# A change to a kernel

A Trainium2 kernel in raw Bass. Each change is traced through the code before it is run; then its result is given, and at the end why.

## The inputs

From the reference program:

~~~python
D_MODEL = 1024
BATCH = 1
SEQ = 512
DEPTH = 2
GRID_W = 64
CTX_LEN = 256
MIX_W = D_MODEL
DA_HEAD_DIM = 64
DA_W = MIX_W // 2
DA_HEADS = DA_W // (2 * DA_HEAD_DIM)
FN_W = MIX_W - DA_W
FN_GROUPS = 4
FN_GW = FN_W // FN_GROUPS
Q_BLOCK = 128
ROPE_THETA = 10000.0
ROPE_AXIS_DIM = DA_HEAD_DIM // 2
HY_FILTER_EMB = 33
HY_FILTER_HIDDEN = 64
HY_DECAY_TARGET = 1e-2
HY_FAST_DECAY = 0.3
HY_SLOW_DECAY = 1.5
FFN_HIDDEN = ((8 * D_MODEL // 3 + 127) // 128) * 128
N_MOD = 6
LN_EPS = 1e-5
F32 = jnp.float32
N_MIXERS = 2
N_HEADS = 8
HEAD_DIM = D_MODEL // N_HEADS
CHUNK = 64
N_GROUPS = 4
EXPERTS_PER_GROUP = 8
N_EXPERTS = N_GROUPS * EXPERTS_PER_GROUP
TOP_K = 2
D_EXPERT = D_MODEL // 2
MOE_BLOCK = 128
EPS = 1e-6
_drawn_inputs = setup_inputs
def setup_inputs(seed=0):
    out = dict(first_inputs(seed))
    for name, value in second_inputs(seed + 1).items():
        if name != "x":
            out[name + "_2"] = value
    return out
def setup_inputs(seed=0):
    import zlib
    import numpy as np
    out = dict(_drawn_inputs(seed))
    spreads = {}
    factors = {'ffn_conv_b': 3.782,
     'da_lam_q2': 2.94,
     'da_subln_g': 8.0,
     'hy_conv_b': 3.182,
     'hy_f_b1': 3.11,
     'hy_f_freq': 4.501,
     'ctx_2': 3.297,
     'c_ctx_2': 4.459,
     'onorm_a_2': 3.862}
    for name, (base, spread) in spreads.items():
        noise = np.random.default_rng([zlib.crc32(name.encode()), seed]).standard_normal(out[name].shape)
        drawn = base * np.exp(spread * noise) if base else spread * noise
        out[name] = jnp.asarray(drawn.astype(out[name].dtype))
    for name, factor in factors.items():
        out[name] = (out[name] * factor).astype(out[name].dtype)
    return out
~~~

## The kernel

This version passes the check below. Parts that the changes do not touch are left out, as marked.

~~~python
import math
from contextlib import ExitStack
import numpy as np
import concourse.bass as bass
from concourse import mybir
F32 = mybir.dt.float32
F32R = mybir.dt.float32r
I32 = mybir.dt.int32
U32 = mybir.dt.uint32
ALU = mybir.AluOpType
ACT = mybir.ActivationFunctionType
AX = mybir.AxisListType
ds = bass.ds
P = 128
D = 1024
KD = D // P
T = 512
# ... lines 18 to 21 left out
ALPHA = (2 * DEPTH) ** 0.25
# ... lines 23 to 25 left out
NT = T // P
NTC = TC // P
NTA = NT + NTC
KEYS = TC + T
SLOTS = 4
SLOT = KD * 512
EXPERTS, GROUPS, PER_GROUP = 32, 4, 8
BLOCKS = 2 * T // P + EXPERTS
# ... lines 34 to 111 left out
class Core:
    def __init__(self, nc, d, stack):
# ... lines 114 to 119 left out
        self.ps = stack.enter_context(nc.psum_tensor("psum", [P, 8, 512], F32))
        self.kept = {}
        self.stage_end = self.sem("stage_end")
# ... lines 123 to 130 left out
    def shared(self, name, n):
        if name not in self.kept:
            self.kept[name] = [self.sem(name), 0]
        s, base = self.kept[name]
        self.kept[name][1] += n
        return s, base
# ... lines 137 to 142 left out
    def view(self, at, *dims):
        n = int(np.prod(dims))
        v = self.columns(at, n)
        if len(dims) == 1:
            return v
        names = "abcde"[:len(dims)]
        return v.rearrange(f"p ({' '.join(names)}) -> p {' '.join(names)}", **dict(zip(names[:-1], dims[:-1])))
# ... lines 150 to 155 left out
    def const(self, name):
        a, n = _CONST_COLS[name]
        return self.columns(CONST0 + a, n)
# ... lines 159 to 179 left out
    def load_slab(self, sp, n):
        if n >= SLOTS:
            sp.wait_ge(self.slab_out[n % SLOTS], n // SLOTS)
# ... lines 183 to 202 left out
    def __init__(self, core):
        self.c = core
    def tensor(self, pe): pass
    def scalar(self, act): pass
# ... lines 207 to 209 left out
class Load(Stage):
    def __init__(self, core):
        super().__init__(core)
        self.loaded, _ = core.shared("loaded", 64)
    def scalar(self, act):
        c, d = self.c, self.c.d
        act.dma_start(c.view(CONST0, NCONST), d["const"]).then_inc(self.loaded, 16)
        act.dma_start(c.view(PAR0, NPAR), d["vectors"]).then_inc(self.loaded, 16)
        act.wait_ge(self.loaded, 32)
        act.dma_start(c.x, d["x_t"].rearrange("(k p) t -> p k t", p=P)).then_inc(self.loaded, 16)
        act.dma_start(c.hc, d["ctx_t"].rearrange("(k p) t -> p k t", p=P)).then_inc(self.loaded, 16)
        a, _ = PAR["c"]
        v = c.view(PAR0 + a, 32)
        act.activation(v, v, ACT.Silu)
class Loaded(Stage):
    def scalar(self, act):
        act.wait_ge(self.c.shared("loaded", 0)[0], 64)
class LoadContext(Stage):
    def __init__(self, core):
        super().__init__(core)
        self.loaded, self.base = core.shared("loaded", 16)
    def scalar(self, act):
        act.dma_start(self.c.hc, self.c.d["ctx2_t"].rearrange("(k p) t -> p k t", p=P)).then_inc(self.loaded, 16)
        act.wait_ge(self.loaded, self.base + 16)
class Modulation(Stage):
    def __init__(self, core, layer, w, bias, cond, cond_ctx, acc=None, slabs=(0, 12)):
        super().__init__(core)
        self.layer, self.bias, self.w = layer, bias, w
        self.acc = W0 if acc is None else acc
        self.first, self.slabs = slabs[0], slabs[1] - slabs[0]
        self.jobs = [[(cond, 4 * s)] + ([(cond_ctx, 48 + 4 * s)] if cond_ctx and s < 4 else []) for s in range(*slabs)]
        self.n = []
        if acc is None:
            for s in range(self.slabs):
                self.add_slab()
        self.summed, self.base = core.shared("mod_summed", self.before(self.slabs))
        self.turned, _ = core.shared("mod_turned", self.before(self.slabs))
# ... lines 247 to 249 left out
    def before(self, s):
        return sum(len(x) for x in self.jobs[:s])
    def vector_slab(self, dve, s):
# ... lines 253 to 257 left out
        for i, (cond, _) in enumerate(self.jobs[s]):
            if q + i >= 4:
                dve.wait_ge(self.turned, self.base + q + i - 3)
# ... lines 261 to 271 left out
    def tensor_slab(self, pe, s):
        c = self.c
        q = self.before(s)
        for i, (_, col) in enumerate(self.jobs[s]):
# ... lines 276 to 279 left out
            ins.then_inc(self.turned, 1)
    def finish(self, dve):
        c = self.c
        dve.wait_ge(self.turned, self.base + self.before(self.slabs))
# ... lines 284 to 302 left out
    def __init__(self, core, layer, gain, what):
        super().__init__(core)
        self.args = layer, gain, what
# ... lines 306 to 309 left out
class Norm(Stage):
    def __init__(self, core, src, dst, tokens, centre, scale, shift, scratch=None, after=None):
        super().__init__(core)
        self.scratch = W0 if scratch is None else scratch
        self.src, self.dst, self.t, self.centre = src, dst, tokens, centre
        self.scale, self.shift = scale, shift
        self.after, self.next = after, None
# ... lines 317 to 324 left out
        self.tiles, self.tiles0 = core.shared("x_tile", KD)
# ... lines 326 to 330 left out
    def wait_tile(self, eng, k):
        if self.after:
            eng.wait_ge(self.tiles, self.after.tiles0 + k + 1)
# ... lines 334 to 340 left out
        ins = pe.matmul(self.c.ps[:, 0, 0:self.t], self.c.const("one_over_d"), self.src[:, k, :],
                        start=(k == 0), stop=(k == KD - 1))
# ... lines 343 to 346 left out
        ins = pe.matmul(self.c.ps[:, self.bank, 0:self.t], self.c.const("one_over_d"),
                        self.c.view(self.scratch + 512 * k, self.t), start=(k == 0), stop=(k == KD - 1))
# ... lines 349 to 381 left out
    def square(self, act, k):
# ... lines 383 to 385 left out
        act.activation(self.c.view(self.scratch + 512 * k, self.t), src[:, k, :], ACT.Square).then_inc(self.act, 1)
    def scalar(self, act):
# ... lines 388 to 399 left out
        for k in range(KD):
# ... lines 401 to 406 left out
            ins.then_inc(self.tiles, 1)
            if self.next:
                act.wait_ge(self.tiles, self.tiles0 + k + 1)
                self.next.parts.lift(act, self.part(k))
    leads = False
# ... lines 412 to 418 left out
        ins = pe.matmul(out, c.rounded(w), c.rounded(x), start=(start and i == 0), stop=(stop and i == 2))
    return ins
class Parts:
    def __init__(self, core, src, src_high, count, units):
        self.c = core
        self.src = [(v[:, k, :], h[:, k, :]) for v, h in zip(src, src_high) for k in range(KD)]
        self.units = units
        self.raised, self.raised0 = core.shared("parts_raised", len(self.src))
        self.cut, self.cut0 = core.shared("parts_cut", len(self.src) + 1)
        self.made, self.made0 = core.shared("parts_high", count)
        self.low, self.low0 = core.shared("parts_low", count - 1)
# ... lines 430 to 477 left out
    return [core.view(at + KD * P * u, KD, P) for u in range(n)]
class Project(Stage):
# ... lines 480 to 486 stand in the diff
        self.parts = Parts(core, [src], [core.view(room, KD, T)], KD, unit_ring(core, room + KD * T, UNITS))
    def unit(self, m):
        return self.c.slot(self.n[m // 4], KD, 512)[:, :, P * (m % 4):P * (m % 4) + P]
    def tensor(self, pe):
        c = self.c
        for m in range(KD):
# ... lines 493 to 495 left out
            if m >= self.norm.behind:
                self.norm.early(pe, m - self.norm.behind)
        for m in range(KD - self.norm.behind, KD):
# ... lines 499 to 504 stand in the diff
            self.parts.lift(act, k)
        self.parts.make_high(act, 2, self.unit(2), None, 0)
        for m in range(UNITS, KD):
            if m == 4:
                c.arrived(act, self.n[1])
            self.parts.make_high(act, m, self.unit(m), self.full, self.base + m - UNITS + 1)
            if not self.norm.centre and m > UNITS:
                self.norm.square(act, m - UNITS - 1)
    def vector(self, dve):
# ... lines 514 to 522 left out
        for m in range(KD):
# ... lines 524 to 526 left out
            dve.scalar_tensor_tensor(out=c.x[:, m, :], in0=c.ps[:, m, :], scalar=self.gate(m),
                                     in1=c.x[:, m, :], op0=ALU.mult, op1=ALU.add).then_inc(self.tiles, 1)
# ... lines 529 to 555 left out
        self.tiles = [("q", m) for m in range(4)] + [("k", m) for m in range(4)] + [("kc", m) for m in range(4)]
        self.tiles += [("f", m) for m in range(4)] + [("v", t) for t in range(NTA)]
        self.full, self.base = core.shared("tile_full", len(self.tiles))
# ... lines 559 to 618 left out
    def scalar(self, act):
        c = self.c
        act.dma_start(c.view(A_ROPE, 2 * T), c.d["rope"]).then_inc(self.table, 16)
        lam_in = c.shared("att_lam_in", 64)[0]
        for i, n in enumerate(("da_lam_q1", "da_lam_k1", "da_lam_q2", "da_lam_k2")):
            act.dma_start(c.view(A_SMALL, 4)[0:64, i:i + 1], c.d[n].rearrange("a (p b) -> (a p) b", b=1)).then_inc(lam_in, 16)
        for u in range(2, 16):
            if u in (4, 8, 12):
                c.arrived(act, self.n["qkfv"[u // 4]])
            if u >= 4:
                act.wait_ge(self.full, self.base + (u - 4 if u < 8 else u) + 1)
            high(c, act, self.unit_high(u), self.unit(u)).then_inc(self.parts.made, 1)
# ... lines 631 to 664 left out
class Attention(Stage):
# ... lines 666 to 707 left out
    def exponentials(self, act, i):
        act.wait_ge(self.negmax, i + 1)
        if i >= 2:
            act.wait_ge(self.turned, i - 1)
# ... lines 712 to 733 left out
    def tensor(self, pe):
# ... lines 735 to 743 left out
        for i in range(self.TILES):
# ... lines 745 to 753 left out
            ins.then_inc(self.turned, 1)
# ... lines 755 to 761 left out
    def scalar(self, act):
# ... lines 763 to 769 left out
        for i in range(self.TILES):
# ... lines 771 to 773 left out
            act.wait_ge(self.turned, i + 1)
# ... lines 775 to 779 left out
            act.activation(self.raw[:, i, :], c.ps[:, 7, 256:256 + P], ACT.Copy).then_inc(self.kept, 1)
# ... lines 781 to 808 left out
    def turn(self, pe):
        for h in range(HEADS):
# ... lines 811 to 813 left out
            ins.then_inc(self.turned, 1)
    def finish(self, dve):
        for h in range(HEADS):
            dve.wait_ge(self.turned, self.TILES + h + 1)
            dve.tensor_scalar(self.c.view(A_MIX + T * h, T), self.c.ps[:, h, :], self.gain, None, ALU.mult)
class FourierMix(Stage):
    def __init__(self, core, attention):
        super().__init__(core)
        self.attention = attention
        self.full, self.free, self.done = (core.sem("fm_" + n) for n in ("full", "free", "done"))
        self.cs, self.l = attention.cs, attention.l
        self.ab = core.view(A_K, NT, 4, 256)
# ... lines 826 to 881 left out
        self.tiles = [(s, q) for s in range(NF // 2) for q in range(4)]
# ... lines 883 to 959 left out
class FfnOut(Stage):
    def __init__(self, core, i, gate):
        super().__init__(core)
        self.gate, self.leads = gate, False
        self.tiles, self.tiles0 = core.shared("x_tile", KD)
        w = core.d["ffn_w_out"][i]
        self.n = [core.slab(row_slab(w, 512 * s, min(512 * s + 512, FFN))) for s in range(6)]
        self.full, self.base = core.shared("tile_full", KD)
        self.cut, self.cut0 = core.shared("parts_cut", NF)
        self.low, self.low0 = core.shared("parts_low", NF)
        self.made, self.made0 = core.shared("parts_high", NF)
        self.free, self.free0 = core.shared("parts_free", NF - 1)
        self.raised, self.raised0 = core.shared("parts_raised", NF)
# ... lines 973 to 995 left out
    def scalar(self, act):
        c = self.c
        for kt in range(NF):
            if kt % 4 == 0:
                c.arrived(act, self.n[kt // 4])
            if kt >= UNITS:
                act.wait_ge(self.free, self.free0 + kt - UNITS + 1)
            high(c, act, self.row_high(kt), self.row(kt)).then_inc(self.made, 1)
            high(c, act, self.src_high(kt), self.src(kt)).then_inc(self.raised, 1)
    def vector(self, dve):
# ... lines 1006 to 1013 left out
        for m in range(KD):
            dve.wait_ge(self.full, self.base + m + 1)
            dve.scalar_tensor_tensor(out=c.x[:, m, :], in0=c.ps[:, m, :], scalar=self.gate(m),
                                     in1=c.x[:, m, :], op0=ALU.mult, op1=ALU.add).then_inc(self.tiles, 1)
Y_K = W0
Y_TAB = Y_K + 2 * NT * D
Y_HF = Y_TAB + 2 * NT * T
# ... lines 1021 to 1049 left out
        core.hy_norm = core.view(ADA0 + 256 - 16, KD)
# ... lines 1051 to 1200 left out
    def scalar(self, act):
        c = self.c
        for j, m in enumerate(self.order):
            act.wait_ge(self.full, self.full0 + j + 1)
            if j + 2 < 24:
                if (j + 2) % 4 == 0:
                    c.arrived(act, self.n[(j + 2) // 4])
                self.parts.make_high(act, j + 2, self.unit(j + 2), None, 0)
            if 10 <= j < 16:
                act.wait_ge(self.conv, self.conv0 + j - 1)
            act.activation(self.dst(j), c.ps[:, j % 7, :], ACT.Identity, scale=c.par("hy_conv_w1", m),
                           bias=c.par("hy_conv_b", m)).then_inc(self.centre, 1)
# ... lines 1213 to 1229 left out
class HyenaConv(Stage):
    def __init__(self, core):
        super().__init__(core)
        (self.table, self.turned, self.turned_out, self.spec, self.prod, self.y, self.y_out) = (
            core.sem("hyc_" + n) for n in ("table", "turned", "turned_out", "spec", "prod", "y", "y_out"))
        self.v, self.x0 = core.view(Y_HB, KD, T), core.view(Y_HF, KD, T)
        self.vt = core.view(Y_VT, NT, D)
        self.tab = core.view(Y_TAB, 2, NT, T)
        self.k = core.view(Y_K, 2, NT, D)
        core.mix = self.x0
    def scalar(self, act):
        act.dma_start(self.tab, self.c.d["hy_fwd"].rearrange("p (a k n) -> p a k n", a=2, k=NT)).then_inc(self.table, 16)
        act.wait_ge(self.prod, 8)
        act.dma_start(self.tab, self.c.d["hy_back"].rearrange("p (a k n) -> p a k n", a=2, k=NT)).then_inc(self.table, 16)
    def tensor(self, pe):
        c = self.c
        for i in range(8):
            t, half = i // 2, i % 2
            if i >= 4:
                pe.wait_ge(self.turned_out, i - 3)
# ... lines 1250 to 1252 left out
            ins.then_inc(self.turned, 1)
        pe.wait_ge(self.turned_out, 8)
# ... lines 1255 to 1273 left out
    def vector(self, dve):
        c = self.c
        for i in range(8):
            t, half = i // 2, i % 2
            dve.wait_ge(self.turned, i + 1)
            dve.tensor_copy(self.vt[:, t, 512 * half:512 * half + 512], c.ps[:, i % 4, :]).then_inc(self.turned_out, 1)
# ... lines 1280 to 1306 left out
B_END = B_Y + KD * T
class ShortConv(Stage):
    def __init__(self, core):
        super().__init__(core)
        w = core.d["w_in_b_2"][0]
        self.order = [m for part in (1, 2, 0) for m in range(8 * part, 8 * part + 8)]
        self.n = [core.slab(k_slab(w, P * self.order[4 * s], P * self.order[4 * s] + 512)) for s in range(6)]
        self.full, self.full0 = core.shared("tile_full", 24)
        self.free, self.free0 = core.shared("tile_used", 24)
        self.parts = Parts(core, [core.h], [core.view(B_END, KD, T)], 24, unit_ring(core, B_END + KD * T, UNITS))
# ... lines 1317 to 1336 left out
    def scalar(self, act):
        c = self.c
        self.parts.make_high(act, 2, self.unit(2), None, 0)
        for j in range(UNITS, 24):
            if j % 4 == 0:
                c.arrived(act, self.n[j // 4])
            self.parts.make_high(act, j, self.unit(j), self.full, self.full0 + j - UNITS + 1)
# ... lines 1344 to 1400 left out
class DeltaGates(Stage):
    def __init__(self, core):
        super().__init__(core)
        self.n = core.slab(k_slab(core.d["w_in_a_2"][0], 4 * D, 4 * D + 32))
        (self.rows, self.full, self.sigmoid, self.shifted, self.soft, self.gate, self.summed) = (
            core.sem("gate_" + n) for n in ("rows", "full", "sigmoid", "shifted", "soft", "gate", "summed"))
        v = core.view
        self.g, self.beta, self.gcum = v(G_G, NTA, 16), v(G_BETA, NTA, 16), v(G_GC, NTA, 16)
        self.t1, self.t2 = v(G_T1, NTA, 16), v(G_T2, NTA, 16)
        self.alog, self.dt = v(G_ROW, 16), v(G_ROW + 16, 16)
    def tensor(self, pe):
# ... lines 1412 to 1422 left out
        pe.matmul(c.ps[:, 2, 0:96], c.const("cum_b"), c.view(G_G, 96), start=True, stop=True).then_inc(self.summed, 1)
# ... lines 1424 to 1457 left out
class DeltaHeads(Stage):
# ... lines 1459 to 1478 left out
        core.mix = v(G_MIX, KD, T)
        self.before = len(core.slabs)
# ... lines 1481 to 1501 left out
    def pool_head(self, pool, h):
# ... lines 1503 to 1514 left out
        def mask(l):
            m = self.c.view(G_MASK + P * (7 * l + 1), P).unsqueeze(1).to_broadcast([P, NTA, P])
            self.wait(pool, h, "tt", l + 1)
            pool.sem_inc(self.settled, 1)
# ... lines 1519 to 1521 left out
        pool.sem_inc(self.settled, 1)
# ... lines 1523 to 1529 left out
        self.wait(pool, h, "turned_out", 2)
        pool.sem_inc(self.settled, 1)
# ... lines 1532 to 1553 left out
    def sync(self, sp):
# ... lines 1555 to 1557 left out
        if self.before >= SLOTS:
            sp.wait_ge(c.slab_out[slot], self.before // SLOTS)
# ... lines 1560 to 1564 left out
        with sp.Fori(0, DHEADS - 1) as h:
            self.wait(sp, h, "full", 6)
            load(h + 1)
        self.wait(sp, DHEADS - 1, "full", 6)
# ... lines 1569 to 1590 left out
    def scalar(self, act):
        for part in range(4):
            self.weight_high(act, 0, part)
        for x_high, x, _ in self.src.values():
            for k in range(KD):
                high(self.c, act, x_high[:, k, :], x[:, k, :]).then_inc(self.raised, 1)
        for i in range(6):
            self.evacuate(act, 0, i)
        self.squares(act, 0)
        self.roots(act, 0, 6, slice(0, NTA + NT))
        self.keep_keys(act, 0)
        with act.Fori(0, DHEADS - 1) as h:
            self.scalar_head(act, h, True)
        self.scalar_head(act, DHEADS - 1, False)
    def project(self, pe, h, i, ks):
# ... lines 1606 to 1620 left out
    def lengths(self, pe, h, squares, roots):
        c, ident = self.c, self.c.const("ident")
# ... lines 1623 to 1630 left out
        self.wait(pe, h, "turned_out", 1)
# ... lines 1632 to 1635 left out
    def turn_values(self, pe, h):
# ... lines 1637 to 1640 left out
        ins.then_inc(self.s["turned"], 1)
    def turn_keys(self, pe, h):
# ... lines 1643 to 1645 left out
        ins.then_inc(self.s["turned"], 1)
    def keep_values(self, dve, h):
        self.wait(dve, h, "turned", 1)
        dve.tensor_copy(self.vt.rearrange("p t n -> p (t n)"), self.c.pair(4, KEYS)).then_inc(self.s["turned_out"], 1)
    def keep_keys(self, act, h):
        self.wait(act, h, "turned", 2)
        act.activation(self.kt.rearrange("p t n -> p (t n)"), self.c.pair(6, KEYS), ACT.Copy).then_inc(self.s["turned_out"], 1)
# ... lines 1653 to 1680 left out
    def roots(self, act, sums, bank, cols):
        act.wait_ge(self.s["sumsq"], sums + 1)
# ... lines 1683 to 1688 left out
    def unit(self, dve, sums, std):
        c = self.c
        self.invert(dve, std, slice(0, NTA + NT))
        dve.wait_ge(self.s["sumsq"], sums + 2)
# ... lines 1693 to 1695 left out
    def tensor_head(self, pe, h, more):
        c, s = self.c, self.s
        ident = c.const("ident")
# ... lines 1699 to 1711 left out
        self.wait(pe, h, "turned_out", 2)
# ... lines 1713 to 1724 left out
        def place(l):
            self.wait(pe, h, "tt", l + 1)
# ... lines 1727 to 1740 left out
        def update(v, l):
            TT, A = self.lane(l, L_TT, NTA, P), self.lane(l, L_A, NTA, P)
            self.wait(pe, h, "a_out", 2 * l + 1 if v == 1 else 4 * v - 3 + l)
            for t in range(NTA):
# ... lines 1745 to 1747 left out
                ins = pe.matmul(c.pair(4 * l + 2, KEYS)[:, cols], A[:, t, :], TT[:, t, :], start=False, stop=True,
                                skip_group_check=True)
# ... lines 1750 to 1806 left out
        for t in range(NT):
            ins = pe.matmul(c.ps[:, 2, P * t:P * t + P], self.root[:, NTA + NT + t:NTA + NT + t + 1].to_broadcast([P, P]),
                            ident, start=True, stop=True)
# ... lines 1810 to 1817 left out
    def scalar_head(self, act, h, more):
# ... lines 1819 to 1835 left out
        def keep_masked(v, l):
            self.wait(act, h, "a", 2 * v - 1 + l)
            act.activation(self.lane(l, L_A, KEYS), c.pair(4 * l, KEYS), ACT.Copy).then_inc(s["a_out"], 1)
        def keep_update(v, l):
# ... lines 1840 to 1843 left out
            act.activation(self.lane(l, L_TT, KEYS), c.pair(4 * l + 2, KEYS), ACT.Copy).then_inc(s["a_out"], 1)
# ... lines 1845 to 1854 left out
        for i in range(2 * NTA):
            l = i % 2
            self.wait(act, h, "vn", i + 1)
            act.activation(self.st(l, 2), c.ps[:, 2 * l, P:2 * P], ACT.Copy).then_inc(s["vn_out"], 1)
# ... lines 1859 to 1865 left out
        act.activation(self.o, c.ps[:, 1, :], ACT.Copy).then_inc(s["vn_out"], 1)
# ... lines 1867 to 1874 left out
    def vector_head(self, dve, h, more):
# ... lines 1876 to 1888 left out
        ident = c.const("ident").unsqueeze(1).to_broadcast([P, NTA, P])
# ... lines 1890 to 1899 left out
        def first(l):
# ... lines 1901 to 1907 left out
            dve.drain().then_inc(s["tt"], 1)
# ... lines 1909 to 1974 left out
        dve.scalar_tensor_tensor(out=c.view(G_MIX, KD * T)[:, ds(h * T, T)], in0=self.o, scalar=c.par("onorm_a"),
                                 in1=self.z_now, op0=ALU.mult, op1=ALU.mult)
# ... lines 1977 to 1984 stand in the diff
M_IDX = M_KEEP + 112
M_GI = M_KEEP + 200
M_SLOT = W0
M_HI = M_SLOT + 2 * SLOT
M_S = M_HI + 2 * SLOT
# ... lines 1990 to 1992 left out
M_G = HC0
M_GT = H0
# ... lines 1995 to 2015 stand in the diff
            a = at[0]
            at[0] += int(np.prod(dims))
            return v(a, *dims)
        self.new = new
        self.lg = new(NT, 36)
# ... lines 2021 to 2040 stand in the diff
        act.wait_ge(self.placed, self.base["placed"] + 16 * 8)
        act.dma_start(c.view(M_IDX, BLOCKS + 2, 2).bitcast(I32), c.d["table"].rearrange("(b p) c -> p b c", p=P))\
            .then_inc(self.back, 16)
# ... lines 2044 to 2049 stand in the diff
        pool.memset(self.padv, PAD)
        pool.memset(c.view(M_G, 2, D), 0.0)
        if self.i == 0:
            pool.memset(c.view(M_Y, 2, D), 0.0)
        pool.drain().then_inc(self.vals_done, 1)
        pool.wait_ge(self.vals_done, self.base["vals_done"] + 1)
        pool.dma_start(c.d["table"].rearrange("(p b) c -> p (b c)", p=P), self.padv).then_inc(self.filled, 16)
        pool.wait_ge(self.filled, self.base["filled"] + 16)
        pool.wait_ge(self.dest_done, self.base["dest_done"] + 1)
        for k in range(2):
            for t in range(NT):
                pool.indirect_dma_start(c.d["table"], bass.IndirectOffsetOnAxis(ap=self.dest[:, k, t:t + 1], axis=0),
                                        self.vals[:, k, t, :], None).then_inc(self.placed, 16)
        pool.wait_ge(self.placed, self.base["placed"] + 16 * 8)
# ... lines 2064 to 2073 stand in the diff
            if i >= 4:
                pe.wait_ge(self.turned_out, self.base["turned_out"] + i - 3)
            for m in range(4):
# ... lines 2077 to 2088 stand in the diff
        iota = c.const("iota")
        def row(v, n, m):
            return v.unsqueeze(1).to_broadcast([P, n, m])
        def col(v, m):
            return v.unsqueeze(2).to_broadcast([P, v.shape[1], m])
        def tt(out, a, b, op):
            dve.tensor_tensor(out, a, b, op)
            dve.drain()
# ... lines 2097 to 2105 left out
        def first_max(e, n):
            top, idx, hot = new(NT), new(NT), new(NT, n)
            reduce(top, e, ALU.max)
            tt(hot, e, col(top, n), ALU.is_ge)
            ts(hot, hot, -100.0, 100.0, ALU.mult, ALU.add)
            tt(hot, hot, row(iota[:, 0:n], NT, n), ALU.add)
            reduce(idx, hot, ALU.min)
# ... lines 2113 to 2126 stand in the diff
        dve.reciprocal(sg, sg)
        dve.drain()
        tt(group_w, top, sg, ALU.mult)
        pick, le, m8 = new(NT, GROUPS, PER_GROUP), new(NT, PER_GROUP), new(NT)
        for t in range(NT):
            dve.tensor_tensor(pick[:, t], self.lg[:, t, GROUPS:36].rearrange("p (g e) -> p g e", g=GROUPS),
# ... lines 2133 to 2142 left out
        tt(self.e8, self.e8, h1, ALU.add)
        e2, i2, h2 = first_max(self.e8, PER_GROUP)
        den = new(NT)
        tt(den, e1, e2, ALU.add)
        dve.reciprocal(den, den)
        dve.drain()
        tt(den, den, group_w, ALU.mult)
        wt = c.view(M_WT, NT, 2)
        tt(wt[:, :, 0], den, e1, ALU.mult)
        tt(wt[:, :, 1], den, e2, ALU.mult)
        for k, idx in enumerate((i1, i2)):
            eid = new(NT)
            dve.scalar_tensor_tensor(out=eid, in0=gi, scalar=float(PER_GROUP), in1=idx, op0=ALU.mult, op1=ALU.add)
# ... lines 2156 to 2166 stand in the diff
            ts(part, cnt, float(P * b), None, ALU.is_gt)
            tt(nb, nb, part, ALU.add)
        dve.tensor_tensor_scan(ends, c.const("ones")[:, 0:EXPERTS], nb, 0.0, ALU.mult, ALU.add)
        dve.drain()
        tt(part, ends, nb, ALU.subtract)
        ts(part, part, float(P), None, ALU.mult)
        tt(base, base, row(part, NT, EXPERTS), ALU.add)
        for k in range(2):
            tt(self.hot[:, k], self.hot[:, k], base, ALU.mult)
# ... lines 2176 to 2183 stand in the diff
        even = new(BLOCKS // 2)
        ts(even, iota[:, 0:BLOCKS:2], ends[:, EXPERTS - 1:EXPERTS], None, ALU.is_lt)
# ... lines 2186 to 2197 stand in the diff
        self.scatter = [core.shared(f"expert_scatter{b}", 0)[0] for b in range(2)]
        (self.clear, self.turned, self.gt_high, self.gt, self.silu, self.prod, self.hturned, self.ht_high, self.ht,
         self.y_out, self.gidx, self.sidx, self.settled, self.made, self.low, self.multiplied) = (
            core.shared("expert_" + n, 0)[0] for n in ("clear", "turned", "gt_high", "gt", "silu", "prod",
                "hturned", "ht_high", "ht", "y_out", "gidx", "sidx", "settled", "made", "low", "multiplied"))
        v = core.view
        self.g, self.y_sb = v(M_G, 2, D), v(M_Y, 2, D)
        self.gt_hi, self.gt_lo = v(M_GT, KD, P), v(M_GT + D, KD, P)
        self.s_sb, self.hh = v(M_S, 512), v(M_HH, 512)
        self.ht_hi, self.ht_lo = v(M_HT, 4, P), v(M_HT + 512, 4, P)
        self.plan = v(M_PLAN + 48 * i, BLOCKS + 1).bitcast(I32)
        self.plan_first = v(M_PLAN, BLOCKS + 1).bitcast(I32)
        self.idx = v(M_IDX, BLOCKS + 2, 2).bitcast(I32)
# ... lines 2211 to 2214 left out
    def steps(self, eng):
        more = eng.value_load(self.plan[0:1, BLOCKS:BLOCKS + 1], min_val=3, max_val=BLOCKS // 2 - 1)
        if self.i == 0:
            return 0, more
        first = eng.value_load(self.plan_first[0:1, BLOCKS:BLOCKS + 1], min_val=3, max_val=BLOCKS // 2 - 1)
# ... lines 2220 to 2222 left out
    def unit_high(self, o, u):
        at = (6 * (o + self.i) + u) % self.DEEP
        return self.c.view(M_HI + SLOT // 2 * at, SLOT // 2)
# ... lines 2226 to 2228 left out
    def wait_units(self, eng, i, o, u):
        eng.wait_ge(self.multiplied, self.units(i, o, u, self.ROOM))
# ... lines 2231 to 2237 stand in the diff
            s = 3 * (o % 2) + j
            if not fresh:
                self.wait_units(sp, i, o - 2 + j // 2, (1, 3, 5)[j])
            if after:
                sp.wait_ge(after, 16 * i + 16)
# ... lines 2243 to 2248 stand in the diff
        load(0, first, 0, 2, True)
        load(0, first, 2, 0)
        load(0, first, 2, 1)
        load(0, first, 1, 2, True)
        with sp.Fori(0, more - 1) as step:
# ... lines 2254 to 2265 left out
    def settle(self, pool):
        pool.sem_inc(self.settled, 1)
# ... lines 2268 to 2275 left out
    def scatter_rows(self, pool, b):
        pool.indirect_dma_start(self.c.d["pair_rows"],
                                bass.IndirectOffsetOnAxis(ap=self.si[:, b:b + 1].bitcast(U32), axis=0),
                                self.y_sb[:, b, :], None,
                                bounds_check=2 * T - 1, oob_is_err=False).then_inc(self.scatter[b], 16)
    def scatter_block(self, pool, step, i, o):
# ... lines 2282 to 2288 left out
        self.scatter_rows(pool, b)
    def gpsimd(self, pool):
        if self.i == 0:
            pool.memset(self.si, PAD)
# ... lines 2293 to 2301 stand in the diff
            self.settle(pool)
# ... lines 2303 to 2308 stand in the diff
        with pool.Fori(0, more - 1) as step:
            i = first + step
# ... lines 2311 to 2320 left out
    def tensor(self, pe):
        c = self.c
        ident = c.const("ident")
        first, more = self.steps(pe)
        if self.i == 0:
            for s in (self.silu, self.prod, self.hturned, self.y_out):
                pe.sem_inc(s, 1)
            pe.sem_inc(self.multiplied, self.ROOM)
        def turn(i, o):
            b = o % 2
            pe.wait_ge(self.gather[b], 16 * i + (16 * (o // 2) + 16))
            for half in range(2):
# ... lines 2333 to 2335 left out
                ins.then_inc(self.turned, 1)
# ... lines 2337 to 2350 left out
        def result(i, o):
            pe.wait_ge(self.ht, 2 * i + o)
# ... lines 2353 to 2389 left out
    def scalar(self, act):
        c = self.c
        first, more = self.steps(act)
        def make_high(i, o, u):
# ... lines 2394 to 2398 left out
            act.activation(c.rounded(self.unit_high(o, u)), self.unit_raw(o, u), ACT.Copy).then_inc(self.made, 1)
# ... lines 2400 to 2403 left out
        def gt(i, o):
            for half in range(2):
                act.wait_ge(self.turned, 4 * i + (2 * o + half + 1))
                act.activation(c.rounded(self.gt_hi[:, 4 * half:4 * half + 4, :].rearrange("p k n -> p (k n)")),
                               c.ps[:, half, :], ACT.Copy).then_inc(self.gt_high, 1)
        def ht(i, o):
            act.wait_ge(self.hturned, 2 * i + (o + 2))
            act.activation(c.rounded(self.ht_hi.rearrange("p k n -> p (k n)")), c.ps[:, 4, :], ACT.Copy).then_inc(self.ht_high, 1)
        def result(i, o):
            self.wait_units(act, i, o, 5)
            self.wait_sent(act, i, o - 1)
            act.activation(self.y_sb[:, (o - 1) % 2, 512:D], c.ps[:, 6, :], ACT.Copy).then_inc(self.y_out, 1)
# ... lines 2416 to 2451 left out
    def vector(self, dve):
# ... lines 2453 to 2467 left out
        def ht(i, o):
            dve.wait_ge(self.ht_high, 2 * i + (o + 1))
            hi, lo = (v.rearrange("p k n -> p (k n)") for v in (self.ht_hi, self.ht_lo))
            dve.tensor_tensor(c.rounded(lo), c.ps[:, 4, :], c.rounded(hi), ALU.subtract).then_inc(self.ht, 1)
# ... lines 2472 to 2511 left out
class Combine(Stage):
    def __init__(self, core, i, gate):
        super().__init__(core)
        self.i, self.gate, self.leads = i, gate, False
        self.tiles, self.tiles0 = core.shared("x_tile", KD)
        self.rows, self.rows0 = core.shared("combine_rows", 16 * NT)
        self.sum, self.sum0 = core.shared("combine_sum", NT)
        self.turned, self.turned0 = core.shared("combine_turned", KD)
        self.y = core.view(W0, NT, 2, D)
    def scalar(self, act):
        rows = self.c.d["pair_rows"].rearrange("(k t p) n -> p t k n", k=2, t=NT)
        for t in range(NT):
            act.dma_start(self.y[:, t], rows[:, t]).then_inc(self.rows, 16)
    def vector(self, dve):
# ... lines 2526 to 2533 left out
        for m in range(KD):
            dve.wait_ge(self.turned, self.turned0 + m + 1)
            dve.scalar_tensor_tensor(out=c.x[:, m, :], in0=c.ps[:, m, :], scalar=self.gate(m), in1=c.x[:, m, :],
                                     op0=ALU.mult, op1=ALU.add).then_inc(self.tiles, 1)
    def tensor(self, pe):
        c = self.c
        pe.wait_ge(self.sum, self.sum0 + NT)
        for m in range(KD):
            for t in range(NT):
                ins = pe.transpose(c.ps[:, m, P * t:P * t + P], self.y[:, t, 0, P * m:P * m + P], c.const("ident"))
            ins.then_inc(self.turned, 1)
class Store(Stage):
    def __init__(self, core):
        super().__init__(core)
        self.stored, self.base = core.shared("loaded", 16)
    def scalar(self, act):
        act.dma_start(self.c.d["out"].rearrange("(k p) t -> p k t", p=P), self.c.h).then_inc(self.stored, 16)
        act.wait_ge(self.stored, self.base + 16)
def stages(core):
    c, d = core, core.d
    out = []
    def add(s, joined=False):
        s.joined, s.index = joined, len(out)
        s.number = sum(not q.joined for q in out)
        out.append(s)
        return s
    def g(layer, what):
        return lambda m: c.ada(layer, what, m)
# ... lines 2562 to 2564 left out
    for i in range(2):
# ... lines 2566 to 2570 left out
        before = add(Norm(c, c.x, c.h, T, True, g(i, 1), g(i, 0), scratch=Y_HF if i else W0), joined=True)
# ... lines 2572 to 2583 left out
        project = add(Project(c, w, mix, g(i, 2), ALPHA, room=W0), joined=True)
        norm = project.norm = add(Norm(c, c.x, c.x, T, True, p(f"ln1_g{i}"), p(f"ln1_b{i}"), after=project), joined=True)
        norm = add(Norm(c, c.x, c.h, T, True, g(i, 4), g(i, 3), after=norm), joined=True)
# ... lines 2587 to 2594 left out
    for i in range(2):
        l = 2 + i
        if i == 0:
            add(Gains(c, l, f"norm_mix{i}", 1), joined=True)
            add(Gains(c, l, f"norm_ffn{i}", 4), joined=True)
            add(Gains(c, l, "norm_mix0", 7), joined=True)
            add(LoadContext(c))
            add(Norm(c, c.hc, c.hc, TC, False, g(l, 7), g(l, 6)), joined=True)
            add(Norm(c, c.x, c.h, T, False, g(l, 1), g(l, 0)))
# ... lines 2604 to 2606 left out
        else:
            add(Gains(c, l, f"norm_mix{i}", 1), joined=True)
            add(Gains(c, l, f"norm_ffn{i}", 4), joined=True)
            norm = add(Norm(c, c.x, c.h, T, False, g(l, 1), g(l, 0), scratch=B_END + 7 * D, after=combine), joined=True)
            mixer = add(ShortConv(c))
            norm.follow(mixer, True)
# ... lines 2613 to 2621 stand in the diff
    add(Norm(c, c.x, c.h, T, False, p("final_norm"), None, scratch=B_END + 7 * D, after=combine))
    add(Store(c))
    return out
def build(nc, d):
    with ExitStack() as stack:
        core = Core(nc, d, stack)
        plan = stages(core)
        block = stack.enter_context(nc.Block())
        def meet(eng, s):
            if not s.joined:
                eng.drain().then_inc(core.stage_end, 1)
                eng.wait_ge(core.stage_end, 4 * (s.number + 1))
        @block.sync
        def _(sp):
            n = 0
            for s in plan:
# ... lines 2638 to 2642 left out
                if isinstance(s, Experts):
# ... lines 2644 to 2647 left out
                    sp.wait_ge(core.stage_end, 4 * (s.number + 1))
                    combine = plan[s.index + 1]
                    sp.wait_ge(combine.rows, combine.rows0 + 16 * NT)
# ... lines 2651 to 2719 left out
~~~

## The check

Each version is built for the chip and then run in the instruction-level simulator with its race detector on. The run must end, and the outputs must be finite and agree with the reference within bounds. A version can fail by a data race, a semaphore race, a deadlock, NaN or inf, wrong values, a read of memory that it has not written, or a refusal by the build. The simulator fills memory that was never written with NaN and refuses most reads of bytes that still belong to an earlier tile.

## Change 1, to the kernel above

~~~diff
--- before.py
+++ after.py
@@ -480,7 +480,7 @@
     def __init__(self, core, w, src, gate, keep, room):
         super().__init__(core)
         self.gate, self.keep = gate, keep
-        self.norm, self.leads = None, True
+        self.norm, self.leads, self.route = None, True, None
         self.tiles, self.tiles0 = core.shared("x_tile", KD)
         self.n = [core.slab(k_slab(w, 512 * s, 512 * s + 512)) for s in range(2)]
         self.full, self.base = core.shared("tile_full", KD)
@@ -499,6 +499,8 @@
             self.norm.early(pe, m)
     def scalar(self, act):
         c = self.c
+        if self.route:
+            self.route.fetch(act)
         c.arrived(act, self.n[0])
         self.parts.open_high(act, self.unit(0), self.unit(1))
         for k in range(KD):
@@ -1977,8 +1979,8 @@
         self.end(dve, h)
 R_HT = W0
 R_W = R_HT + NT * D
-R_SM = R_W + KD * 36
-R_END = R_SM + 3600
+R_SM = R_W
+R_END = R_SM + 4000
 M_KEEP = W0 + WORK - 256
 M_WT = M_KEEP
 M_PLAN = M_KEEP + 8
@@ -1995,21 +1997,21 @@
 PAD = 1 << 20
 TABLE = (BLOCKS + 2) * P
 class Route(Stage):
-    def __init__(self, core, i):
+    def __init__(self, core, i, norm):
         super().__init__(core)
-        self.i = i
-        self.per = {"w": 32, "turned": 8, "turned_out": 8, "stored": 16, "logits": 1, "gsub": 1, "gexp": 1,
+        self.i, self.norm = i, norm
+        self.per = {"w": 32, "turned": 8, "turned_out": 8, "stored": 16, "logits": 2, "rowed": 1, "gsub": 1, "gexp": 1,
                     "esub": 1, "eexp": 1, "rank": 1, "filled": 16, "placed": 128, "back": 16,
-                    "hot_done": 1, "dest_done": 1, "vals_done": 1}
+                    "hot_done": 1, "dest_done": 1, "vals_done": 1, "planned": 1}
         self.base = {}
         for n, k in self.per.items():
             self.base[n] = core.shared("route_" + n, k)[1]
         (self.w, self.turned, self.turned_out, self.stored, self.logits, self.gsub, self.gexp, self.esub,
          self.eexp, self.rank, self.filled, self.placed, self.back, self.hot_done, self.dest_done,
-         self.vals_done) = (
+         self.vals_done, self.rowed, self.planned) = (
             core.shared("route_" + n, 0)[0] for n in ("w", "turned", "turned_out", "stored", "logits",
                 "gsub", "gexp", "esub", "eexp", "rank", "filled", "placed", "back", "hot_done",
-                "dest_done", "vals_done"))
+                "dest_done", "vals_done", "rowed", "planned"))
         v = core.view
         at = [R_SM]
         def new(*dims):
@@ -2021,20 +2023,32 @@
         self.eg, self.e8 = new(NT, GROUPS), new(NT, PER_GROUP)
         self.hot = new(2, NT, EXPERTS)
         self.both = new(NT, EXPERTS)
+        self.sums = new(NT + 1, EXPERTS)
         self.destf = new(2, NT)
         self.dest = new(2, NT).bitcast(U32)
         self.vals = new(2, NT, 2).bitcast(I32)
         self.padv = new(2 * (BLOCKS + 2)).bitcast(I32)
         self.ht = v(R_HT, NT, D)
-        self.rw = v(R_W, KD, 36)
-    def scalar(self, act):
-        c, d = self.c, self.c.d
+        self.rw = v(M_G, KD, 36)
+        self.lg_rows = v(M_HI, T)
+    def fetch(self, act):
+        d = self.c.d
         act.dma_start(self.rw[:, :, 0:GROUPS], d["router_g_2"][self.i].rearrange("(k p) n -> p k n", p=P)).then_inc(self.w, 16)
         act.dma_start(self.rw[:, :, GROUPS:36], d["router_e_2"][self.i].rearrange("(k p) n -> p k n", p=P)).then_inc(self.w, 16)
+    def keep_rows(self, act, i):
+        act.wait_ge(self.turned, self.base["turned"] + i + 1)
+        act.activation(self.ht[:, i // 2, 512 * (i % 2):512 * (i % 2) + 512], self.c.ps[:, i % 4, :], ACT.Copy)\
+            .then_inc(self.turned_out, 1)
+    def scalar(self, act):
+        c = self.c
         act.wait_ge(self.gsub, self.base["gsub"] + 1)
         act.activation(self.eg, self.eg, ACT.Exp).then_inc(self.gexp, 1)
+        for i in range(4):
+            self.keep_rows(act, i)
         act.wait_ge(self.esub, self.base["esub"] + 1)
         act.activation(self.e8, self.e8, ACT.Exp).then_inc(self.eexp, 1)
+        for i in range(4, 8):
+            self.keep_rows(act, i)
         act.wait_ge(self.turned_out, self.base["turned_out"] + 8)
         act.dma_start(c.d["h_rows"].rearrange("(t p) n -> p t n", p=P), self.ht).then_inc(self.stored, 16)
         act.wait_ge(self.stored, self.base["stored"] + 16)
@@ -2044,6 +2058,8 @@
         act.wait_ge(self.back, self.base["back"] + 16)
     def gpsimd(self, pool):
         c = self.c
+        pool.wait_ge(self.logits, self.base["logits"] + 1)
+        pool.sem_inc(c.shared("expert_settled", 0)[0], 1)
         for k in range(2):
             for j in range(2):
                 pool.iota(self.vals[:, k, :, j], [[P, NT]], base=T * k * j, channel_multiplier=1)
@@ -2064,10 +2080,14 @@
     def tensor(self, pe):
         c = self.c
         pe.wait_ge(self.w, self.base["w"] + 32)
+        for k in range(KD):
+            pe.wait_ge(self.norm.tiles, self.norm.tiles0 + k + 1)
+            ins = pe.matmul(c.ps[0:36, 6, :], self.rw[:, k, :], c.h[:, k, :], start=(k == 0), stop=(k == KD - 1))
+        ins.then_inc(self.logits, 1)
+        pe.wait_ge(self.rowed, self.base["rowed"] + 1)
         for t in range(NT):
-            for k in range(KD):
-                ins = pe.matmul(c.ps[:, 6, 36 * t:36 * t + 36], c.h[:, k, P * t:P * t + P], self.rw[:, k, :],
-                                start=(k == 0), stop=(k == KD - 1))
+            ins = pe.transpose(c.ps[:, 7, 36 * t:36 * t + 36], self.lg_rows[0:36, P * t:P * t + P],
+                               c.const("ident")[0:36, 0:36])
         ins.then_inc(self.logits, 1)
         for i in range(8):
             t, half = i // 2, i % 2
@@ -2077,12 +2097,10 @@
                 ins = pe.transpose(c.ps[:, i % 4, P * m:P * m + P], c.h[:, 4 * half + m, P * t:P * t + P], c.const("ident"))
             ins.then_inc(self.turned, 1)
         pe.wait_ge(self.hot_done, self.base["hot_done"] + 1)
-        for t in range(NT):
-            for b in range(t + 1):
-                pe.matmul(c.ps[:, 7, 32 * t:32 * t + 32], c.const("before" if b == t else "ones"), self.both[:, b, :],
-                          start=(b == 0), stop=(b == t))
-        for t in range(NT):
-            ins = pe.matmul(c.ps[:, 7, 128:160], c.const("ones"), self.both[:, t, :], start=(t == 0), stop=(t == NT - 1))
+        pe.matmul(c.ps[:, 5, 0:32 * (NT + 1)], c.const("ones"), self.sums.rearrange("p t e -> p (t e)"),
+                  start=True, stop=False, skip_group_check=True)
+        ins = pe.matmul(c.ps[:, 5, 0:32 * NT], c.const("before"), self.both.rearrange("p t e -> p (t e)"),
+                        start=False, stop=True, skip_group_check=True)
         ins.then_inc(self.rank, 1)
     def vector(self, dve):
         c, new = self.c, self.new
@@ -2113,14 +2131,14 @@
             tt(hot, row(iota[:, 0:n], NT, n), col(idx, n), ALU.is_equal)
             return top, idx, hot
         dve.wait_ge(self.logits, self.base["logits"] + 1)
-        dve.tensor_copy(self.lg, c.ps[:, 6, 0:36 * NT].rearrange("p (t n) -> p t n", t=NT))
+        dve.tensor_copy(self.lg_rows[0:36, :], c.ps[0:36, 6, :]).then_inc(self.rowed, 1)
+        dve.memset(self.sums[:, 0, :], 0.0)
+        dve.wait_ge(self.logits, self.base["logits"] + 2)
+        dve.tensor_copy(self.lg, c.ps[:, 7, 0:36 * NT].rearrange("p (t n) -> p t n", t=NT))
         dve.drain()
         mg, sg, group_w = new(NT), new(NT), new(NT)
         reduce(mg, self.lg[:, :, 0:GROUPS], ALU.max)
         dve.tensor_tensor(self.eg, self.lg[:, :, 0:GROUPS], col(mg, GROUPS), ALU.subtract).then_inc(self.gsub, 1)
-        for i in range(8):
-            dve.wait_ge(self.turned, self.base["turned"] + i + 1)
-            dve.tensor_copy(self.ht[:, i // 2, 512 * (i % 2):512 * (i % 2) + 512], c.ps[:, i % 4, :]).then_inc(self.turned_out, 1)
         dve.wait_ge(self.gexp, self.base["gexp"] + 1)
         reduce(sg, self.eg, ALU.add)
         top, gi, ghot = first_max(self.eg, GROUPS)
@@ -2156,11 +2174,13 @@
             dve.drain()
             tt(self.hot[:, k], row(iota[:, 0:EXPERTS], NT, EXPERTS), col(eid, EXPERTS), ALU.is_equal)
         tt(self.both, self.hot[:, 0], self.hot[:, 1], ALU.add)
+        for t in range(NT):
+            tt(self.sums[:, t + 1, :], self.sums[:, t, :], self.both[:, t, :], ALU.add)
         dve.drain().then_inc(self.hot_done, 1)
         dve.wait_ge(self.rank, self.base["rank"] + 1)
         cnt, nb, part, ends, base = new(EXPERTS), new(EXPERTS), new(EXPERTS), new(EXPERTS), new(NT, EXPERTS)
-        dve.tensor_copy(cnt, c.ps[:, 7, 128:160])
-        dve.tensor_copy(base, c.ps[:, 7, 0:128].rearrange("p (t e) -> p t e", t=NT))
+        dve.tensor_copy(cnt, c.ps[:, 5, 128:160])
+        dve.tensor_copy(base, c.ps[:, 5, 0:128].rearrange("p (t e) -> p t e", t=NT))
         dve.drain()
         ts(nb, cnt, 0.0, None, ALU.is_gt)
         for b in range(1, NT):
@@ -2176,8 +2196,7 @@
             reduce(self.destf[:, k, :], self.hot[:, k], ALU.add)
         dve.tensor_copy(self.dest, self.destf)
         dve.drain().then_inc(self.dest_done, 1)
-        planf, cmp = new(48), c.view(R_HT, BLOCKS, EXPERTS)
-        dve.wait_ge(self.stored, self.base["stored"] + 16)
+        planf, cmp = new(48), c.view(M_HI + T, BLOCKS, EXPERTS)
         tt(cmp, row(ends, BLOCKS, EXPERTS), col(iota[:, 0:BLOCKS], EXPERTS), ALU.is_le)
         reduce(planf[:, 0:BLOCKS], cmp, ALU.add)
         ts(planf[:, 0:BLOCKS], planf[:, 0:BLOCKS], float(EXPERTS - 1), None, ALU.min)
@@ -2186,12 +2205,13 @@
         reduce(planf[:, BLOCKS:BLOCKS + 1], even, ALU.add)
         ts(planf[:, BLOCKS:BLOCKS + 1], planf[:, BLOCKS:BLOCKS + 1], -1.0, None, ALU.add)
         dve.tensor_copy(c.view(M_PLAN + 48 * self.i, BLOCKS + 1).bitcast(I32), planf[:, 0:BLOCKS + 1])
+        dve.drain().then_inc(self.planned, 1)
 class Experts(Stage):
     DEEP = 4
     ROOM = 12
-    def __init__(self, core, i, weights):
+    def __init__(self, core, i, weights, route):
         super().__init__(core)
-        self.i = i
+        self.i, self.route = i, route
         self.w1, self.w3, self.w2 = (core.d[w][i] for w in weights)
         self.w_in = [core.shared(f"expert_in{j}", 0)[0] for j in range(6)]
         self.gather = [core.shared(f"expert_gather{b}", 0)[0] for b in range(2)]
@@ -2231,7 +2251,7 @@
     def wait_sent(self, eng, i, o):
         eng.wait_ge(self.scatter[o % 2], 16 * i + (16 * (o // 2) + 16))
     def sync(self, sp):
-        sp.wait_ge(self.c.stage_end, 4 * self.number)
+        sp.wait_ge(self.route.planned, self.route.base["planned"] + 1)
         first, more = self.steps(sp)
         def load(step, i, o, j, fresh=False, after=None):
             e = sp.value_load(self.plan[0:1, ds(2 * step + o, 1)], min_val=0, max_val=EXPERTS - 1)
@@ -2243,6 +2263,7 @@
             src = (self.w1, self.w3, self.w2)[j][ds(e, 1)].rearrange("a (k p) n -> p (a k) n", p=P)
             sp.dma_start(self.slot(s, *((KD, 512) if j < 2 else (4, D))), src).then_inc(self.w_in[s], 16)
         load(0, first, 0, 0, True)
+        sp.wait_ge(self.c.stage_end, 4 * self.number)
         load(0, first, 0, 1, True, self.gather[0])
         load(0, first, 1, 0, True)
         load(0, first, 1, 1, True)
@@ -2293,9 +2314,6 @@
             pool.drain().then_inc(self.clear, 1)
             pool.wait_ge(self.clear, 1)
         first, more = self.steps(pool)
-        if self.i == 0:
-            for b in range(2):
-                self.scatter_rows(pool, b)
         def gather_next(step, i, o):
             pool.wait_ge(self.gather[o % 2], 16 * i + (16 * (o // 2)))
             pool.wait_ge(self.turned, 4 * i + (2 * o - 2))
@@ -2303,6 +2321,9 @@
             self.gather_block(pool, step, i, o)
         for b in range(2):
             self.gather_block(pool, 0, first, b)
+        if self.i == 0:
+            for b in range(2):
+                self.scatter_rows(pool, b)
         gather_next(0, first, 2)
         gather_next(0, first, 3)
         self.scatter_block(pool, 0, first, 0)
@@ -2613,9 +2634,10 @@
             mix, w = c.view(B_Y, KD, T), d["w_out_b_2"][0]
         room = B_END if i else W0
         project = add(Project(c, w, mix, g(l, 2), 1.0, room=room), joined=True)
-        project.norm = add(Norm(c, c.x, c.h, T, False, g(l, 4), g(l, 3), scratch=room + 7 * D, after=project))
-        add(Route(c, i))
-        ex = Experts(c, i, ("w1_2", "w3_2", "w2_2"))
+        project.norm = add(Norm(c, c.x, c.h, T, False, g(l, 4), g(l, 3), scratch=room + 7 * D, after=project), joined=True)
+        route = project.route = Route(c, i, project.norm)
+        add(route)
+        ex = Experts(c, i, ("w1_2", "w3_2", "w2_2"), route)
         ex.at = len(c.slabs)
         add(ex)
         combine = add(Combine(c, i, g(l, 5)), joined=True)
~~~

### Trace

1. The diff, in order.
- Project gains `route`; its ACT stream first issues `fetch`, two DMAs on `w`.
- `R_SM` moves onto `R_W`, and its span becomes 4000 columns.
- Route takes `norm`. `logits` becomes 2 per route, with new `rowed` and `planned`. `sums` is [5, 32] per partition, `rw` moves to `M_G`, and `lg_rows` is at `M_HI`.
- The copies into `ht` move from DVE to ACT (`keep_rows`, banks 0 to 3).
- Pool waits on `logits` and adds one to `expert_settled`.
- PE makes logits as [36, 512] in bank 6, turns them into bank 7, and takes ranks in bank 5.
- DVE loses its wait on `stored`; `cmp` moves to `M_HI + T`; `planned` is signalled.
- SP starts Experts on `planned`, loads one weight, then waits on `stage_end`.
- Pool issues the two initial scatters after the first two gathers.
- The Norm before Route becomes joined.

2. Do the new semaphores keep their bases? Each is allocated through `core.shared("route_" + n, k)`. `logits` gets two PE increments, matching 2, so layer 1 starts at base 2. `rowed` and `planned` get one each from DVE. `w` gets 16 + 16 = 32 from `fetch`, and PE waits for all 32. The tuple order agrees with the list of names, both ending in `rowed`, `planned`. Counts agree.

3. With Norm joined, does Route's PE touch h or a bank too early? PE waits `norm.tiles0 + k + 1` before reading `c.h[:, k, :]`: +1 for k=0, +5 for k=4, +8 for k=7. Those increments stand on ACT's last per-tile instruction. Project's banks 0 to 7 are read by DVE before x tile m is counted, and the norm needs all eight tiles before its first output, so bank 6 is free. The norm's bank is set in left-out lines. The transposes into banks 0 to 3 come after the wait for +8, when every norm tile is finished.

4. Who else owns the bytes at `M_G`? `rw` takes 8*36 = 288 columns at HC0, the context's place. For i=0 the context was used by the mixer; the line adding that stage is left out. `fetch` sits in Project, after the mixer in ACT's stream. Pool's `memset(c.view(M_G, 2, D), 0.0)` covers `rw`. Could it wipe the weights under PE? Pool waits `logits` base+1, attached to the k=7 matmul; TensorE matmuls complete in program order, so all eight reads are over. That wait closes it.

5. Scratch overlaps for i=0, room = W0. Parts occupy W0 to W0+4096, the unit ring 3*1024 reaches W0+7168, and the norm's squares run W0+7168 to W0+11264. The new small area is W0+4096 to W0+8096, `lg_rows` W0+8192 to 8704, `cmp` 40*32 = 1280 columns, 8704 to 9984. All lie over that scratch. DVE's first write there follows `logits` base+1, hence all of the norm's tiles, hence its square sums. Pool's `vals` and `padv` follow the same wait. ACT's `ht` writes at W0 follow `turned`, later still. For i=1 `B_Y` is Project's source and is likewise finished. The printed allocations in `new` come to about 850 before the vector part, and the vector part adds well under 3000; 8096 stays below 8192.

6. Logit path. DVE copies `ps[0:36, 6, :]` to `lg_rows[0:36, :]` and increments `rowed`; PE waits on it. Transpose t reads [36, 128] with a 36 by 36 identity and writes 128 by 36 at columns 36t: 0, 36, 72, 108, ending at 144 in bank 7. Only partitions 0 to 35 are read, all written. DVE waits base+2, copies, and drains. The old matmuls took the same sum over k, so values agree.

7. Could the move to ACT deadlock? DVE gives `gsub`; ACT does exp and `gexp`, then keeps 0 to 3 on `turned` 1 to 4. PE issues those without waiting on `turned_out`. PE at i=4 waits `turned_out` 1, at i=7 it waits 4, all from the first ACT group. ACT then waits `esub`, which DVE reaches after `gexp`. ACT keeps 4 to 7 on `turned` 5 to 8, and PE goes on to `hot_done`, which DVE gives after `eexp`. No cycle. A bank is rewritten only after its `turned_out`, so ACT and PE do not meet in one bank.

8. Ranks. `sums[0]` is zeroed and `sums[t+1] = sums[t] + both[t]`, with a drain after each `tt`. The first matmul starts a group over 160 columns: column block t gets totals of earlier blocks, block 4 the full count at 128:160. The second, `start=False`, covers 0:128 and adds `before` times both. The Trainium skill's PSUM page says a matmul without `first_mm` adds where the bit is set, and the first matmul set it there. Block 0 becomes 0 + before*both[0], block 3 the totals of 0, 1, 2 plus its own; this equals the removed loops, in small exact integers.

9. The removed `stored` wait protected `cmp` over `R_HT`. `cmp` now lies at W0+8704, outside `ht` (W0 to W0+4096), so the h_rows DMA reads undisturbed bytes. ACT still waits `stored` before the stage ends, ahead of Pool's gathers.

10. SP's early load. It follows `planned`, which follows DVE's drain after the plan copy, so `value_load` reads finished bytes. The load goes to slot s = 0. `slot` is left out; `M_SLOT` has room for two slots and the other four match `SLOTS`. If slot 0 is a slab slot, its last readers, in Project or an earlier stage, are all before `planned`. Remaining loads, including any at W0 over `ht`, stay behind `stage_end`.

11. Scatters. `si` is set to PAD and cleared through `clear` before either gather; `scatter_rows` reads `si` and zeroed `y_sb`. ACT writes `y_sb` for o-1 = 0 only after scatter[0] reaches 16, which these scatters supply. Pool issues them without waiting on anything new, and before `gather_next`. `gather_block`'s body is left out, but it takes no scatter argument.

12. Does the extra `expert_settled` increment upset a count? The printed uses only increment it, on Pool alone, after a wait; no printed line waits on it.

13. Weighed up: the riskiest new access is the expert weight DMA issued before the stage meeting, closed by `planned` for slab slot readers; next is Pool's memset over `rw`, closed by the `logits` wait. The hidden slot mapping and HC0 users leave some doubt. The forecast is that the version passes.

Verdict before the run: it passes the check (chance of passing: 80 in 100).

### Result

The version passed the check. It also gave the right result on a Trainium2 chip.

## Why change 1 passed

A near version failed with a data race:

~~~text
RaceCondition: Single-core race (core 0)
WRITE(work_rounded) without proper synchronization with prior op WRITE(work) which is Pool instruction #172, but this WRITE is only synchronized with Pool instructions through #171.
Prior Instruction I-19102 :  PL Iota wait:S[stage_end]>=60 out=[dt.int32@work_set+4848:[[24338, 128], [2, 4]]] pattern=[[128, 4]] base=0 channel_multiplier=1 
Current Instruction I-13283 : ACT Activation wait:S[slab_in1]>=496 out=[dt.float32r@work_rounded_set+4096:[[24338, 128], [1, 1024]]] in=[dt.float32@ring_set+4096:[[16384, 128], [512, 8], [1, 128]], 0, 1, 0] func=ActivationFunctionType.Copy  update:S[parts_high]++1
~~~

From that version to this one:

~~~diff
--- before.py
+++ after.py
@@ -2059,10 +2059,10 @@
     def gpsimd(self, pool):
         c = self.c
+        pool.wait_ge(self.logits, self.base["logits"] + 1)
+        pool.sem_inc(c.shared("expert_settled", 0)[0], 1)
         for k in range(2):
             for j in range(2):
                 pool.iota(self.vals[:, k, :, j], [[P, NT]], base=T * k * j, channel_multiplier=1)
         pool.memset(self.padv, PAD)
-        pool.wait_ge(self.logits, self.base["logits"] + 1)
-        pool.sem_inc(c.shared("expert_settled", 0)[0], 1)
         pool.memset(c.view(M_G, 2, D), 0.0)
         if self.i == 0:
~~~

The change sets `joined=True` on the Norm before Route. Pool's stream therefore reaches Route while ACT may still be in Project or Norm. The small buffers, now at `R_SM = R_W`, lie over Project's unit ring, as they did before the change from `R_W + KD * 36`; the meeting after Norm stood between the two uses then. `vals` starts at 4096 + 752 = 4848 (752 = 144 + 16 + 32 + 256 + 128 + 160 + 8 + 8).

The line that keeps this right is `pool.wait_ge(self.logits, self.base["logits"] + 1)`, now ahead of the first `pool.iota`. The increment sits on the last logits matmul. PE issues that only after `pe.wait_ge(self.norm.tiles, self.norm.tiles0 + k + 1)` up to +8, so Project's high-part writes are over.

In the near version that wait stood after the iotas and the `padv` memset. The message shows it: the Iota waits only on `stage_end` >= 60 and writes from work+4848, with nothing ordering it against ACT's `parts_high` Activation, which writes 1024 columns from 4096, that is 4096 to 5119. This is likely Project of i=0, whose `room` is `W0`. `padv` starts at 4864 and lay inside the same ring unit, also unprotected there.

The rule, from the message and the code: an engine's writes into reused scratch need a semaphore path from that scratch's last user, where that is another engine, once the stage meeting is gone.

The trace in hindsight. The forecast was right. Step 5 decided it: it placed the ring at W0+4096 to W0+7168 under the new small area and closed the Pool side with "Pool's `vals` and `padv` follow the same wait"; the near run confirms that this wait matters. Step 13 ranks the weight DMA and the memset over `rw` above the iota writes, which are the place the near run shows breaking. Step 4 gives only ACT's stream order against earlier readers of `HC0`, which does not order other engines; the mixer's meeting is in left-out lines. Steps 3, 10 and 11 rest on left-out bodies, and step 10's slot mapping is a guess. The pass settles these doubts for the simulator and for the chip's result, without proving the mapping.

To carry over. When the meeting between two stages is removed and the later one's scratch lies over the earlier one's buffers, check for each engine that its first write there, iotas and memsets included, comes after a wait that the old users' last access leads to.
